# A change to a kernel

A Trainium2 kernel in raw Bass. Each change is traced through the code before it is run; then its result is given, and at the end why.

## The inputs

From the reference program:

~~~python
D_MODEL = 1024
BATCH = 1
SEQ = 512
DEPTH = 1
GRID_W = 64
CTX_LEN = 256
N_MIXERS = 2
N_A_LAYERS = (DEPTH + N_MIXERS - 1) // N_MIXERS
N_B_LAYERS = DEPTH // N_MIXERS
POOL_WINDOWS = (2, 4, 8, 16)
POOL_GROUPS = 4
POOL_GROUP_DIM = D_MODEL // POOL_GROUPS
NA_HEADS = 16
NA_HEAD_DIM = D_MODEL // NA_HEADS
WIN_H = 8
WIN_W = 16
COL_BAND = 2 * WIN_W
D_FF = 2816
CONV_W = 3
ADA_CHUNKS = 6
EPS = 1e-6
NEG_INF = -1e30
DEPTH_2 = 2
N_GDN_LAYERS = (DEPTH_2 + N_MIXERS - 1) // N_MIXERS
N_GLA_LAYERS = DEPTH_2 // N_MIXERS
CHUNK = 64
CONV_K = 4
GDN_HEADS = 8
GDN_DK = 128
GDN_DV = 256
GDN_KEY = GDN_HEADS * GDN_DK
GDN_VAL = GDN_HEADS * GDN_DV
GDN_QKV = 2 * GDN_KEY + GDN_VAL
GDN_IN = GDN_QKV + GDN_VAL + 2 * GDN_HEADS
GLA_HEADS = 4
GLA_DK = 128
GLA_DV = 256
GLA_KEY = GLA_HEADS * GLA_DK
GLA_VAL = GLA_HEADS * GLA_DV
GLA_RANK = 16
GLA_GATE_NORM = 16.0
GLA_IN = 2 * GLA_KEY + 2 * GLA_VAL + GLA_RANK
DEEP_ALPHA = (2.0 * DEPTH_2) ** 0.25
LN_EPS = 1e-5
RMS_EPS = 1e-6
def setup_inputs(seed=0):
    out = dict(first_inputs(seed))
    for name, value in second_inputs(seed + 1).items():
        if name != "x":
            out[name + "_2"] = value
    return out
def setup_inputs(seed=0):
    import zlib
    import numpy as np
    out = dict(_drawn_inputs(seed))
    spreads = {}
    factors = {'mix_pre_g': 3.259,
     'mix_post_g': 3.391,
     'ffn_pre_g': 2.707,
     'ffn_post_g': 3.387,
     'ffn_conv_b': 6.656,
     'gdn_norm_w_2': 8.0,
     'gla_b_gk_2': 6.773,
     'gla_norm_w_2': 8.0}
    for name, (base, spread) in spreads.items():
        noise = np.random.default_rng([zlib.crc32(name.encode()), seed]).standard_normal(out[name].shape)
        drawn = base * np.exp(spread * noise) if base else spread * noise
        out[name] = __import__('jax').numpy.asarray(drawn.astype(out[name].dtype))
    for name, factor in factors.items():
        out[name] = (out[name] * factor).astype(out[name].dtype)
    return out
~~~

## The kernel

This version passes the check below. Parts that the changes do not touch are left out, as marked.

~~~python
import concourse.bass as bass
from concourse import mybir
from concourse.alu_op_type import AluOpType as ALU
from contextlib import ExitStack
P = 128
T, D = 512, 1024
TT, KD = T // P, D // P
DFF = 2816
FC = DFF // P
POOL_GROUPS, POOL_WINDOWS = 4, (2, 4, 8, 16)
GDIM = D // POOL_GROUPS
BAND = P + 16
H, DK, DV = 8, 128, 256
# ... lines 14 to 45 left out
def build(nc, a, out, debug=None):
# ... lines 47 to 50 left out
    TMP = 1280
# ... lines 52 to 61 left out
    ident = at("ident", CONST, [P])
# ... lines 63 to 124 left out
    tinv = at("tinv", XRES0, [TT, H, P])
    turned_inv = at("turned_inv", TMP, [2, H, P])
# ... lines 127 to 161 left out
    with ExitStack() as ctx:
        ps = ctx.enter_context(nc.psum_tensor("ps", [P, 8, 512], f32))
        made = {}
        def S(name):
            if name not in made:
                made[name] = ctx.enter_context(nc.semaphore(name))
            return made[name]
# ... lines 169 to 173 left out
        def bank2(b):
            return ps[:, b:b + 2, :].rearrange("p b n -> p (b n)")
# ... lines 176 to 179 left out
        def tok(i):
            return slice(i * P, (i + 1) * P)
# ... lines 182 to 187 left out
        def act_slot(k, cols=slice(0, T)):
# ... lines 189 to 207 left out
        def _(sp):
# ... lines 209 to 229 left out
            sp.dma_start(ident[:], a["consts"][:, 0:P]).then_inc(S("ident_in"), 16)
# ... lines 231 to 268 left out
            sp.dma_start(diag[:].rearrange("p r c -> p (r c)"), diag_in.rearrange("b q r c -> (b q) (r c)")).then_inc(S("diag_read"), 16)
# ... lines 270 to 275 left out
            for b in range(4):
                sp.dma_start(diag_block(tinv, b), row_order(diag_out[b])).then_inc(S("diag_read"), 16)
# ... lines 278 to 294 left out
            for half in range(2):
                c = slice(half * 512, half * 512 + 512)
# ... lines 297 to 300 left out
        def _(pool):
# ... lines 302 to 310 left out
            def low(u, s, hi, lo):
                pool.wait_ge(hi_done, u + 1)
                for n in range(0, UNIT, UNIT // 4):
                    part = slice(n, n + UNIT // 4)
# ... lines 315 to 330 left out
            nc.gpsimd.memset(tinv[:], 0.0).then_inc(S("tinv_zero"), 1)
# ... lines 332 to 341 left out
        def _(act):
            def high(u, s, nth, w=None, used=None):
# ... lines 344 to 346 left out
                nc.scalar.activation(wh[:, s if w is None else w, :], raw[:, s, :], ACT.Copy).then_inc(hi_done, 1)
# ... lines 348 to 350 left out
            def high_end(u, hi):
                act.wait_ge(raw_full[u % 2], (u // 2 + 1) * 16)
                nc.scalar.activation(hi, raw[:, u % 2, :], ACT.Copy).then_inc(hi_done, 1)
# ... lines 354 to 367 left out
            def parts_high(stage, tt, b):
                act.wait_ge(S("turned"), (stage + 1) * TT + tt + 1)
                nc.scalar.activation(xth[:, :, tt * P:(tt + 1) * P],
                                     bank2(b).rearrange("p (k n) -> p k n", n=P), ACT.Copy).then_inc(S("parts_hi"), 1)
# ... lines 372 to 412 left out
            for tt in range(TT):
                nc.scalar.activation(xn[:, tt, :], xres[:, tt, :], ACT.Copy, scale=stat[:, 0, tt:tt + 1]).then_inc(S("xn_done"), 1)
            for cb in range(KD):
                act.wait_ge(S("pool_mm"), POOL_GROUPS + cb + 1)
                act.wait_ge(S("cols_done"), 4)
                nc.scalar.activation(pooled[:, cb, :], ps[:, 4 + cb % 4, :], ACT.Copy).then_inc(S("pooled_done"), 1)
            act.wait_ge(S("mods_done"), 2)
            act.wait_ge(S("pooled_done"), KD)
            for cb in range(KD):
                nc.scalar.activation(pooled[:, cb, :], pooled[:, cb, :], ACT.Copy, scale=mod_cols[:, SC1, cb:cb + 1])\
                    .then_inc(S("pooled_done"), 1)
            def norm_square(what, tt):
                act.wait_ge(S("y_mm") if what == "y" else S("x1_done"), tt + 1)
                square_sum(junk[:], bank2(4 + 2 * (tt % 2)) if what == "y" else xres[:, tt, :],
# ... lines 427 to 429 left out
            def norm_scale(tt):
                act.wait_ge(S("inverse_done"), 2 + NORM_ORDER.index(("u", tt)))
                act.wait_ge(S("pool_mm"), POOL_GROUPS + KD)
                nc.scalar.activation(xn[:, tt, :], xres[:, tt, :], ACT.Copy, scale=stat[:, 2, tt:tt + 1]).then_inc(S("xn_done"), 1)
# ... lines 434 to 451 left out
            nc.scalar.activation(ada_part[:, 1, :], ps[:, 1, :], ACT.Copy).then_inc(S("ada_summed"), 1)
# ... lines 453 to 460 left out
            nc.scalar.activation(pooled[:, :, 2 * P:3 * P], bank2(4).rearrange("p (k n) -> p k n", n=P), ACT.Copy).then_inc(S("pooled_written"), 1)
            act.wait_ge(S("mods_done"), 5)
            act.wait_ge(S("pooled_written"), TT)
            for k in range(0, KD, 2):
# ... lines 465 to 467 left out
                nc.scalar.activation(xth[:, k, :], pooled[:, k, :], ACT.Copy).then_inc(S("pooled_done"), 1)
                act.wait_ge(S("pooled_written"), TT + k // 2 + 1)
                nc.scalar.activation(xth[:, k + 1, :], pooled[:, k + 1, :], ACT.Copy).then_inc(S("pooled_done"), 1)
# ... lines 471 to 473 left out
            def conv_middle(i, s, sub):
                chunk = i * 2 + sub + s * FC
# ... lines 476 to 481 left out
                nc.scalar.activation(conv_out[:, s, sub, :], ps[:, 2 * s + sub, :], ACT.Identity,
                                     scale=conv_taps[:, 0, ds(chunk + 2 * FC, 1)],
                                     bias=conv_taps[:, 1, ds(chunk + 2 * FC, 1)]).then_inc(S("conv_mid"), 1)
# ... lines 485 to 514 left out
            for tt in range(TT):
                act.wait_ge(S("proj_mm"), tt + 1)
                square_sum(junk_f[:], bank2(2 * tt), stat[:, 3, tt:tt + 1])
# ... lines 518 to 526 left out
            row(alog_dt[:, 1, :], a["gdn_dt_bias_2"][0], "alog_in")
            def high_gin(n):
                high(U_GIN + n, (U_GIN + n) % 2, (U_GIN + n) // 2, w_slot(U_GIN + n))
            def conv_first(n, sub):
                piece = 2 * n + sub
                if sub == 0:
                    act.wait_ge(S("qkv_half"), n + 1)
                else:
                    act.wait_ge(w_used, U_GIN + n + 1)
                if n >= 9:
                    act.wait_ge(S("v_turned"), 2 * (n - 8))
                act.wait_ge(S("conv_silu"), max(piece - 1, 0))
                act.wait_ge(S("cols_done"), 3)
                ch = (8, 0, 16)[min(n // 4, 2)] + 2 * (n % 4 if n < 8 else n - 8) + sub
                nc.scalar.activation(conv_v[:, sub, :], ps[:, piece_bank(piece), :], ACT.Copy,
                                     scale=gdn_taps[:, 3, ch:ch + 1]).then_inc(S("tap3"), 1)
            def silu(n, sub):
                act.wait_ge(S("qkv_conv"), 2 * n + sub + 1)
                dst = qkt[:, 1 - n // 4, 2 * (n % 4) + sub, :] if n < 8 else conv_v[:, sub, :]
                nc.scalar.activation(dst, conv_v[:, sub, :], ACT.Silu).then_inc(S("conv_silu"), 1)
            def square(n):
                act.wait_ge(S("conv_silu"), 2 * n + 2)
                nc.scalar.activation(squares[:, n], qkt[:, 1 - n // 4, 2 * (n % 4):2 * (n % 4) + 2, :], ACT.Square).then_inc(S("sq_done"), 1)
            def sums_copy(n):
                act.wait_ge(S("ss_mm"), 2 * n + 1)
                nc.scalar.activation(sum_rows[:], ps[:, 6, :], ACT.Copy).then_inc(S("sums_copied"), 1)
# ... lines 553 to 565 stand in the diff
                if level == 6:
                    nc.scalar.activation(prods[i % 2][64:128, :, 0:64], p1[64:128, :, 0:64], ACT.Copy).then_inc(S("prod_done"), 1)
                else:
                    nc.scalar.activation(prods[i % 2][:, :, 0:32], p1[:, :, 0:32], ACT.Copy).then_inc(S("prod_done"), 1)
            def w_copy(i):
                act.wait_ge(S("w_mm"), i)
                nc.scalar.activation(w_neg[:, i], bank2(4 + 2 * (i % 2)).rearrange("p (h n) -> p h n", n=P), ACT.Copy, scale=-1.0)\
                    .then_inc(S("w_done"), 1)
            act.wait_ge(S("ba_mm"), 1)
            act.wait_ge(S("parts_lo"), 1 * TT)
            nc.scalar.activation(ba_cols[:], ps[:, 3, :], ACT.Copy).then_inc(S("ba_exp"), 1)
            conv_first(0, 0)
            act.wait_ge(S("ba_ready"), 1)
            nc.scalar.activation(ba_tmp[:, 0], ba_tmp[:, 0], ACT.Exp, scale=-1.0).then_inc(S("ba_exp"), 1)
            nc.scalar.activation(ba_tmp[:, 2], ba_tmp[:, 2], ACT.Exp).then_inc(S("ba_exp"), 1)
            act.wait_ge(S("ba_exp"), 3)
            nc.scalar.activation(ba_tmp[:, 2], ba_tmp[:, 2], ACT.Ln, bias=1.0).then_inc(S("ba_exp"), 1)
            act.wait_ge(S("alog_in"), 48)
            nc.scalar.activation(alog_dt[:, 0, :], alog_dt[:, 0, :], ACT.Exp).then_inc(S("ba_exp"), 1)
            silu(0, 0)
            conv_first(0, 1)
            high_gin(2)
            silu(0, 1)
            square(0)
            conv_first(1, 0)
            silu(1, 0)
# ... lines 592 to 605 left out
            sums_copy(0)
            decay(0)
            decay(1)
            second(2)
            square(2)
            root(scal[:, RKI, :, 0:4])
            first(3)
            decay(2)
            decay(3)
            second(3)
            square(3)
            first(4)
            sums_copy(1)
            root(scal[:, RKI, :, 4:8])
            for n in range(4, 8):
                if n > 4:
                    first(n)
                second(n)
                square(n)
            first(8)
            second(8)
            sums_copy(2)
            first(9)
            second(9)
            root(scal[:, QS].rearrange("p t h -> p (t h)"))
# ... lines 631 to 644 stand in the diff
            silu(12, 0)
# ... lines 646 to 659 stand in the diff
            silu(14, 0)
            second(14)
            conv_first(15, 0)
            for i in (2, 3):
                w_copy(i)
            silu(15, 0)
            second(15)
            for h in range(H):
                act.wait_ge(S("o_mm"), h + 1)
                square_sum(junk_o[:], ps[:, 4 + h % 2, 0:DV], coef[:, 0, 0, h:h + 1])
                act.wait_ge(S("kv_mm"), h + 1)
                nc.scalar.activation(val[:, 0, h, :], ps[:, 4 + h % 2, 0:DV], ACT.Copy).then_inc(S("o_copied"), 1)
            for n in range(H, TT * H + 1):
                if n < TT * H:
                    i, h = n // H, n % H
                    act.wait_ge(S("o_mm"), n + 1)
                    if i < TT - 1:
                        act.wait_ge(S("kv_mm"), n + 1)
                    nc.scalar.activation(val[:, i, h, :], ps[:, 4 + n % 2, DV:2 * DV], ACT.Copy).then_inc(S("o_copied"), 1)
                if n > H:
                    i, h = (n - 1) // H, (n - 1) % H
                    act.wait_ge(S("o_joined"), n - H)
                    square_sum(junk_o[:], val[:, i, h, :], coef[:, 0, i, h:h + 1])
            root(coef[:, 1].rearrange("p t h -> p (t h)"))
            def output_scale(h):
                act.wait_ge(S("coef_done"), 1)
                for tt in range(TT):
                    sc = nc.scalar.activation(val[:, tt, h, :], val[:, tt, h, :], ACT.Copy, scale=coef[:, 3, tt, h:h + 1])
# ... lines 688 to 696 left out
            def gated_high(p):
                act.wait_ge(S("og_done"), p + 1)
                nc.scalar.activation(ogt_h[:, p, :], ps[:, 4 + p % 4, :], ACT.Copy).then_inc(S("ogt_hi"), 1)
# ... lines 700 to 729 left out
            nc.scalar.activation(gk_low[:], ps[:, 2, :], ACT.Copy).then_inc(S("gk_low_done"), 1)
            def qk_unit(j):
# ... lines 732 to 735 left out
                nc.scalar.activation(dst, ps[:, 2 * (j % 2):2 * (j % 2) + 2, :], ACT.Copy,
# ... lines 737 to 751 left out
            def value_pair(p, tt):
                dst = (vg if p < LIN_V // 2 else gg)[:, tt, 2 * (p % (LIN_V // 2)):2 * (p % (LIN_V // 2)) + 2, :]
                nc.scalar.activation(dst.rearrange("p h n -> p (h n)"), ps[:, tt, :], ACT.Copy if p < LIN_V // 2 else ACT.Silu)\
                    .then_inc(S("lv_done"), 1)
            for j in range(LIN_V + LIN_GATE):
# ... lines 757 to 763 left out
                if j == 1:
                    act.wait_ge(S("kd_turned"), LH)
                    for h in range(LH):
                        nc.scalar.activation(kd_tok[:, h], ps[:, 4 + h, :].rearrange("p (t n) -> p t n", n=P), ACT.Copy)\
# ... lines 768 to 791 left out
            nc.scalar.activation(wh_last[:], raw[:, (UNITS - 1) % 2, :], ACT.Copy).then_inc(hi_done, 1)
            layer_norm_sums(TT)
        @block.vector
        def _(v):
# ... lines 796 to 810 left out
            def parts_low(stage, tt, b):
                v.wait_ge(S("parts_hi"), stage * TT + tt + 1)
                cols = slice(tt * P, (tt + 1) * P)
                V.tensor_tensor(xtl[:, :, cols], bank2(b).rearrange("p (k n) -> p k n", n=P),
# ... lines 815 to 824 left out
            V.tensor_copy(pool_scale_row[:], bank2(2)).then_inc(S("vec_done"), 1)
            v.wait_ge(S("vec_mm"), 2)
            V.tensor_copy(post1_row[:], bank2(0)).then_inc(S("vec_done"), 1)
# ... lines 828 to 852 left out
            def add_mixed(tt):
                y = bank2(4 + 2 * (tt % 2))
# ... lines 855 to 857 left out
            def turned_out(tt):
                v.wait_ge(S("turned"), tt + 1)
                V.tensor_copy(pooled[:, :, tt * P:(tt + 1) * P],
                              bank2(4 + 2 * (tt % 2)).rearrange("p (k n) -> p k n", n=P)).then_inc(S("pooled_written"), 1)
# ... lines 862 to 866 left out
            def scale_weights(part):
                v.wait_ge(S("pool_in"), 32)
                v.wait_ge(S("vec_done"), 2)
                g = slice(2 * part, 2 * part + 2)
# ... lines 871 to 888 left out
            V.tensor_tensor(g1_row[:], bank2(2), post1_row[:], ALU.mult).then_inc(S("mods_done"), 1)
# ... lines 890 to 923 left out
            def up_taps(i, s, sub):
                chunk = i * 2 + sub + s * FC
                src, dst = ps[:, 2 * s + sub, :], conv_out[:, s, sub, :]
                v.wait_ge(S("conv_mid"), i * 4 + 2 * s + sub + 1)
                V.scalar_tensor_tensor(dst[:, 1:T], src[:, 0:T - 1], conv_taps[:, 0, ds(chunk, 1)], dst[:, 1:T],
                                       ALU.mult, ALU.add).then_inc(S("conv_left"), 1)
                v.wait_ge(S("conv_left"), i * 4 + 2 * s + sub + 1)
                V.scalar_tensor_tensor(dst[:, 0:T - 1], src[:, 1:T], conv_taps[:, 1, ds(chunk, 1)], dst[:, 0:T - 1],
# ... lines 932 to 974 left out
            V.tensor_tensor(g2_row[:], bank2(6), post2_row[:], ALU.mult).then_inc(S("mods_done"), 1)
# ... lines 976 to 992 left out
            for tt in range(TT):
                inv_root(stat[:, 3, tt:tt + 1], D, EPS, 3 * TT + tt + 1)
                V.scalar_tensor_tensor(f_scaled[:, tt, :], bank2(2 * tt), stat[:, 3, tt:tt + 1], g2_row[:],
# ... lines 996 to 1035 left out
            def key_factors(half):
                roots[0] += 1
                v.wait_ge(S("root_done"), roots[0])
                hs = slice(4 * half, 4 * half + 4)
# ... lines 1040 to 1050 left out
                nn.then_inc(S("neg_done"), 1)
            def substitute(first, last):
                for j in range(first, last - 1, -1):
                    n = 31 - j
                    prod = outer[:, 0:j * n].rearrange("p (r c) -> p r c", c=n)
                    done = 2 * (30 - j) + 1
                    v.wait_ge(S("diag_done"), done)
                    V.tensor_tensor(prod, diag[:, 0:j, j:j + 1].broadcast_to([P, j, n]), diag[:, j:j + 1, j + 1:32].broadcast_to([P, j, n]),
                                    ALU.mult).then_inc(S("diag_done"), 1)
                    v.wait_ge(S("diag_done"), done + 1)
                    V.tensor_tensor(diag[:, 0:j, j + 1:32], diag[:, 0:j, j + 1:32], prod, ALU.add).then_inc(S("diag_done"), 1)
            def attention(c):
                i, g = cell(c)
                v.wait_ge(S("kq_mm"), c + 1)
                for h in range(4 * g, 4 * g + 4):
                    at_ = V.scalar_tensor_tensor(attn[:, i, h, :], ps[:, cell_bank(16 + c), (h % 4) * P:(h % 4 + 1) * P],
                                                 scal[:, RK, i, h:h + 1], attn[:, i, h, :], ALU.mult, ALU.mult)
                at_.then_inc(S("attn_done"), 1)
            def values(h, half):
                v.wait_ge(S("v_turned"), 2 * h + half + 1)
                if h == 0:
                    v.wait_ge(S("ss_mm"), 5)
                V.tensor_tensor(val[:, 2 * half:2 * half + 2, h, :], ps[:, 3, :].rearrange("p (t n) -> p t n", n=DV),
                                scal[:, RKI, 2 * half:2 * half + 2, h:h + 1].broadcast_to([P, 2, DV]), ALU.mult).then_inc(S("val_done"), 1)
            def level_5(i):
                v.wait_ge(S("yy_mm"), 4 * (i // 2) + i % 2 + 1)
# ... lines 1077 to 1082 stand in the diff
                V.tensor_copy(tinv[0:64, i, :, 64:128], y[0:64, :, 64:128]).then_inc(S("y_done"), 1)
            def keys_in(i):
                v.wait_ge(S("ktok_mm"), i + 1)
                V.tensor_tensor(prods[i % 2][:], bank2(4 + 2 * (i % 2)).rearrange("p (h n) -> p h n", n=P),
                                scal[:, KEG, i, :].unsqueeze(2).broadcast_to([P, H, P]), ALU.mult).then_inc(S("kin_done"), 1)
            def keys_decayed(i):
                v.wait_ge(S("ktok_mm"), i + 1)
                V.tensor_tensor(qkt[:, 1, :, tok(i)], bank2(4 + 2 * (i % 2)).rearrange("p (h n) -> p h n", n=P),
                                scal[:, KDS, i, :].unsqueeze(2).broadcast_to([P, H, P]), ALU.mult).then_inc(S("kdec_done"), 1)
            def solved_values(h):
                v.wait_ge(S("u_mm"), h + 1)
                V.tensor_tensor(val[:, :, h, :], bank2(solve_bank(h)).rearrange("p (t n) -> p t n", n=DV),
                                scal[:, VSC, :, h:h + 1].broadcast_to([P, TT, DV]), ALU.mult).then_inc(S("u_done"), 1)
            v.wait_ge(S("masks_in"), 64)
            V.tensor_scalar(mask_add[:], tri[:], -1.0, 1e30, ALU.add, ALU.mult).then_inc(S("gates_ready"), 1)
            ba = ps[:, 6, 64:128].rearrange("p (t n) -> p t n", n=2 * H)
            v.wait_ge(S("ba_turned"), 1)
            v.wait_ge(S("alog_in"), 48)
            V.tensor_tensor(ba_tmp[:, 1], ba[:, :, H:2 * H], alog_dt[:, 1, :].unsqueeze(1).broadcast_to([P, TT, H]), ALU.add)\
                .then_inc(S("ba_z"), 1)
            V.tensor_copy(ba_tmp[:, 0], ba[:, :, 0:H]).then_inc(S("ba_z"), 1)
            v.wait_ge(S("ba_z"), 2)
            V.scalar_tensor_tensor(ba_tmp[:, 2], ba_tmp[:, 1], -1.0, ba_tmp[:, 1], ALU.mult, ALU.min).then_inc(S("ba_ready"), 1)
            taps(0, 0)
            v.wait_ge(S("ba_exp"), 5)
            V.tensor_scalar(ba_tmp[:, 0], ba_tmp[:, 0], 1.0, None, ALU.add).then_inc(S("ba_z"), 1)
# ... lines 1109 to 1150 left out
            v.wait_ge(S("diag_read"), 16)
# ... lines 1152 to 1163 left out
            substitute(11, 10)
            taps(8, 1)
            attention(1)
            attention(2)
            values(0, 0)
            values(0, 1)
            taps(9, 0)
            substitute(9, 8)
            taps(9, 1)
            query_sums()
            attention(3)
            attention(4)
            values(1, 0)
            substitute(7, 6)
            values(1, 1)
            taps(10, 0)
            substitute(5, 1)
            attention(5)
            roots[0] += 1
            v.wait_ge(S("root_done"), roots[0])
            step(V.reciprocal(scal[:, QA], scal[:, QS]))
            step(V.tensor_scalar(scal[:, QS], scal[:, QA], KEY_SCALE, None, ALU.mult))
            step(V.scalar_tensor_tensor(scal[:, QA], scal[:, QA], KEY_SCALE * KEY_SCALE / DV, scal[:, QA], ALU.mult, ALU.mult))
            taps(10, 1)
            attention(6)
# ... lines 1189 to 1198 stand in the diff
            level_6(0)
            level_6(1)
            taps(12, 1)
            keys_in(1)
            keys_decayed(1)
# ... lines 1204 to 1213 stand in the diff
            level_6(2)
            level_6(3)
            taps(14, 1)
            keys_in(2)
            keys_decayed(2)
            keys_in(3)
            values(6, 0)
            values(6, 1)
            taps(15, 0)
            for h in range(4):
                solved_values(h)
            taps(15, 1)
            for h in range(4, 7):
                solved_values(h)
            def new_state(i, h):
                n = i * H + h
                v.wait_ge(S("kv_mm"), n + 1)
                kv = ps[:, 6 + n % 2, 0:DV]
                if i == 0:
                    V.tensor_copy(state[:, h, :], kv).then_inc(S("s_done"), 1)
                else:
                    V.scalar_tensor_tensor(state[:, h, :], state[:, h, :], scal[:, GL, i, h:h + 1], kv, ALU.mult, ALU.add)\
                        .then_inc(S("s_done"), 1)
            def join_outputs(i, h):
                n = i * H + h
# ... lines 1239 to 1278 left out
            def layer_norm(stage, name, summed, banks, split=None, halved=None):
                def residual(tt):
                    v.wait_ge(S("proj_mm"), stage * TT + tt + 1)
                    V.scalar_tensor_tensor(xres[:, tt, :], xres[:, tt, :], ALPHA, bank2(banks[tt]), ALU.mult, ALU.add,
# ... lines 1283 to 1285 left out
                def residual_halves(tt):
                    for half in range(2):
                        c = slice(half * 512, half * 512 + 512)
# ... lines 1289 to 1302 left out
                def scale(tt):
                    inverse(mv[:, tt, 1:2])
                    own("ln_step")
                    for c in (slice(0, 512), slice(512, D)) if tt == halved else (slice(0, D),):
# ... lines 1307 to 1338 left out
            def merge(item):
                mask = (ident[:] if item == 0 else masks[:, item - 1, :]).bitcast(u32).unsqueeze(1).broadcast_to([P, TT, P])
# ... lines 1341 to 1408 left out
        def _(pe):
            X = nc.tensor
            def turn(o, x, n=P):
                return X.transpose(o, x, ident[0:n, 0:n])
            def keep_busy(n, b):
                for _ in range(n):
                    X.matmul(ps[:, b, 0:256], ones[:, 0:1].broadcast_to([P, P]), group_rows[:, 0:1].broadcast_to([P, 256]),
# ... lines 1416 to 1420 left out
            turn(ps[:, 6, 0:62], rows[0:62, 0, :], 62)
            turn(ps[:, 7, 16:16 + 4 * FC], rows[0:4 * FC, 1, :], 4 * FC)
            turn(ps[:, 7, 16 + 4 * FC:16 + 8 * FC], rows[0:4 * FC, 2, :], 4 * FC)
            turn(ps[:, 7, 16 + 8 * FC:16 + 8 * FC + P], rows[:, 3, :]).then_inc(S("rows_turned"), 1)
            def ada_unit(j, n, b):
                u, o = 4 * j + n, slice((n % 2) * UC, (n % 2 + 1) * UC)
# ... lines 1427 to 1429 left out
                for k in range(KD):
                    c = 32 * (k % 4)
                    mm = X.matmul(ps[c:c + 32, b + n // 2, o], c_col[:, k:k + 1].broadcast_to([P, 32]), ada[:, u % ADA_SLOTS, k, :],
                                  start=(k < 4), stop=(k >= 4))
                mm.then_inc(S("ada_used"), 1)
            def mod_col(j, b, half):
                pe.wait_ge(S("ada_summed"), 2 * j + half + 1)
                for k in range(4):
                    n = 4 * half + k
                    for c in range(0, P, 32):
                        mm = X.matmul(ps[c:c + 32, b, n:n + 1], ada_part[:, half, k * P + c:k * P + c + 32], group_rows[:, 0:1],
# ... lines 1441 to 1443 left out
            def mod_row(j, b):
                for half in range(2):
                    pe.wait_ge(S("ada_summed"), 2 * j + half + 1)
                    mm = X.matmul(ps[:, b + half, :], group_rows[:, 0:1].broadcast_to([P, P]), ada_part[:, half, :], start=True, stop=True)
                mm.then_inc(S("mod_mm"), 1)
            def pool_block(cb):
                if cb >= 4:
                    pe.wait_ge(S("pooled_done"), cb - 3)
                for tt in range(TT):
# ... lines 1453 to 1455 left out
                    mm = X.matmul(ps[:, 4 + cb % 4, c0:c0 + nc_], xn[:, tt, cb * P:(cb + 1) * P],
                                  pool_band[:, cb // 2, tt, 0:nc_], start=(tt == 0), stop=(tt == TT - 1), skip_group_check=True)
                mm.then_inc(S("pool_mm"), 1)
            def mixed(tt):
                if tt >= 2:
                    pe.wait_ge(S("x1_done"), tt - 1)
                for g in range(POOL_GROUPS):
# ... lines 1463 to 1465 left out
                    for k in range(2):
                        mm = X.matmul(ps[:, 4 + 2 * (tt % 2) + g // 2, (g % 2) * GDIM:(g % 2 + 1) * GDIM],
                                      pooled[:, 2 * g + k, tt * P:(tt + 1) * P], pool_w[:, g, k, :], start=(k == 0), stop=(k == 1))
                mm.then_inc(S("y_mm"), 1)
            def turn_tile(x, b):
                for k in range(KD):
                    mm = turn(ps[:, b + k // 4, (k % 4) * P:(k % 4 + 1) * P], x[:, k * P:(k + 1) * P])
# ... lines 1473 to 1481 left out
            for r, b in ((0, 2), (32, 0)):
                for half in range(2):
                    mm = X.matmul(ps[:, b + half, :], ones[r:r + 1, 0:1].broadcast_to([1, P]), vec_rows[r:r + 1, half * 512:half * 512 + 512],
# ... lines 1485 to 1490 left out
            for g in range(POOL_GROUPS):
                for tt in range(TT):
                    c0, nc_ = band_start(tt), band_cols(tt)
                    mm = X.matmul(ps[:, 4 + g, c0:c0 + nc_], ones[:, 0:1].broadcast_to([P, P]), pool_band[:, g, tt, 0:nc_],
# ... lines 1495 to 1542 left out
            def col_chunk(slot, sub, o, split=None, cols=slice(0, T), release=0):
                whk = wh[:, slot, :].rearrange("p (k n) -> p k n", n=UC)
                wlk = wl[:, slot, :].rearrange("p (k n) -> p k n", n=UC)
                c = slice(sub * P, (sub + 1) * P)
# ... lines 1547 to 1566 left out
            for half in range(2):
                mm = X.matmul(ps[:, 6 + half, :], ones[:, 0:1].broadcast_to([P, P]), g2_acc[:, half * 512:half * 512 + 512], start=True, stop=True)
# ... lines 1569 to 1571 left out
            def down_unit(u0, n, lh, ll, ready, turn_done, banks_read=None, between=None):
                def product(u, tt, half, kk):
# ... lines 1574 to 1576 left out
                    c = slice(half * 512, half * 512 + 512)
                    return mm3(ps[:, 2 * tt + half, :], lh(k, tt), ll(k, tt), whk[:, kk, c], wlk[:, kk, c],
                               k == 0, k == 2 * n - 1)
                for u in range(n - 2):
# ... lines 1581 to 1593 left out
                    elif u == 0 and between:
# ... lines 1595 to 1620 left out
            def first_unit(u, stage, turn_done, narrow_half, halfway=None):
                slot = w_slot(u)
                def quarter(sub, part, release=0):
                    cols = slice(part * 256, part * 256 + 256)
# ... lines 1625 to 1644 left out
            def narrow(b, w, part):
                cols = slice(part * 256, part * 256 + 256)
                for kk in range(0, KD, 4):
                    for x in (xth, xtl):
                        for c in range(4):
                            mm = X.matmul(ps[32 * c:32 * c + 32, b, cols], w[:, kk + c, :], x[:, kk + c, cols].bitcast(f32),
# ... lines 1651 to 1661 left out
            def turn_gates(mm):
                mm.then_inc(S("qkv_half"), 1)
                pe.wait_ge(S("ba_exp"), 1)
                for tt in range(TT):
                    o = 2 * H * (TT + tt)
                    mm = X.matmul(ps[:, 6, o:o + 2 * H], ba_cols[:, tok(tt)], group_sum[:], start=True, stop=True)
                mm.then_inc(S("ba_turned"), 1)
            def chunk(n, sub, *between, end=()):
                piece = 2 * n + sub
                if sub == 0:
                    pe.wait_ge(unit_split, U_GIN + n + 1)
                reused = piece - 3 if piece < 2 * GIN_QK else piece - 2
                if reused > 0:
                    pe.wait_ge(S("qkv_conv"), reused)
                mm = col_chunk(w_slot(U_GIN + n), sub, ps[:, piece_bank(piece), :],
                               lambda k: [step() for at_k, step in between if at_k == k])
                mm.then_inc(S("qkv_half") if sub == 0 else w_used, 1)
                for step in end:
                    step()
            def sums(n):
# ... lines 1682 to 1689 left out
                for u in range(first, last + 1):
                    j = (u - first) // 2
                    for sub in range(2):
                        c = 2 * (u % 2) + sub
                        mm = X.matmul(ps[32 * c:32 * c + 32, 6, :], one_col[:, 32 - j:64 - j], squares[:, u, sub, :],
                                      start=(j == 0), stop=(u + 2 > last))
                mm.then_inc(S("ss_mm"), 1)
            def turn_sums(n):
                pe.wait_ge(S("sums_copied"), n + 1)
                for tt in range(TT):
                    mm = turn(ps[:, 6, tok(tt)], sum_rows[:, tok(tt)])
                mm.then_inc(S("ss_mm"), 1)
            def gc_row(c):
# ... lines 1703 to 1707 left out
                for h in range(4 * g, 4 * g + 4):
                    mm = X.matmul(ps[:, cell_bank(c), (h % 4) * P:(h % 4 + 1) * P], scal[:, GLOG, i, h:h + 1].broadcast_to([P, P]), tri[:],
                                  start=True, stop=True)
                mm.then_inc(S("gcrow_mm"), 1)
            def keys_keys(c):
# ... lines 1713 to 1718 left out
                for h in range(4 * g, 4 * g + 4):
                    mm = X.matmul(ps[:, cell_bank(8 + c), (h % 4) * P:(h % 4 + 1) * P], qkt[:, 1, h, tok(i)], qkt[:, 1, h, tok(i)],
                                  start=True, stop=True)
                mm.then_inc(S("kk_mm"), 1)
            def keys_queries(c):
                i, g = cell(c)
                if c < 3:
                    pe.wait_ge(S("neg_done"), c + 6)
                else:
                    pe.wait_ge(S("attn_done"), c - 2)
                pe.wait_ge(S("conv_silu"), 4 * g + 12)
                for h in range(4 * g, 4 * g + 4):
                    mm = X.matmul(ps[:, cell_bank(16 + c), (h % 4) * P:(h % 4 + 1) * P], qkt[:, 1, h, tok(i)], qkt[:, 0, h, tok(i)],
                                  start=True, stop=True)
                mm.then_inc(S("kq_mm"), 1)
            def turn_values(h, half):
                pe.wait_ge(S("conv_silu"), 16 + 2 * h + 2)
                if h or half:
                    pe.wait_ge(S("val_done"), 2 * h + half)
                if h == H - 1:
                    pe.wait_ge(S("u_done"), 6)
                for tt in (2 * half, 2 * half + 1):
                    for sub in range(2):
                        o = (tt % 2) * DV + sub * P
                        mm = turn(ps[:, 3, o:o + P], conv_v[:, sub, tok(tt)])
# ... lines 1744 to 1772 stand in the diff
                    o = head2(4 + 2 * (i % 2), h)
                    if level == 6:
                        mm = X.matmul(o[64:128, 0:64], neg[0:64, i, h, 64:128], turned_inv[0:64, i % 2, h, 0:64], start=True, stop=True)
                    else:
                        for r in (slice(0, 64), slice(64, 128)):
                            k = slice(r.start, r.start + 32)
                            mm = X.matmul(o[r, 0:32], neg[k, i, h, r], turned_inv[k, i % 2, h, 0:32], start=True, stop=True)
                mm.then_inc(S("p1_mm"), 1)
            def level_second(i, level):
                n = 4 * (i // 2) + i % 2 + (3 if level == 6 else 1)
                pe.wait_ge(S("prod_done"), n)
                for h in range(H):
                    o = head2(4 + 2 * (i % 2), h)
                    if level == 6:
                        mm = X.matmul(o[0:64, 64:128], prods[i % 2][64:128, h, 0:64], tinv[64:128, i, h, 64:128], start=True, stop=True)
                    else:
                        for r in (slice(0, 64), slice(64, 128)):
                            m, n = slice(r.start, r.start + 32), slice(r.start + 32, r.stop)
                            mm = X.matmul(o[m, n], prods[i % 2][r, h, 0:32], tinv[r, i, h, n], start=True, stop=True)
                mm.then_inc(S("yy_mm"), 1)
            def turn_keys_of(i):
                pe.wait_ge(S("y_done"), 4 * (i // 2) + i % 2 + 3)
                for h in range(H):
                    mm = turn(head2(4 + 2 * (i % 2), h), qkt[:, 1, h, tok(i)])
                mm.then_inc(S("ktok_mm"), 1)
            def key_weights(i):
                pe.wait_ge(S("kin_done"), i)
                pe.wait_ge(S("kdec_done"), 1 if i == 1 else 3)
                for h in range(H):
                    mm = X.matmul(head2(4 + 2 * (i % 2), h), prods[i % 2][:, h, :], tinv[:, i, h, :], start=True, stop=True)
                mm.then_inc(S("w_mm"), 1)
            def solve_values(h):
                b = solve_bank(h)
                pe.wait_ge(S("val_done"), max(2 * h + 2, 14 if h == 5 else 0))
                if h < 2:
                    pe.wait_ge(S("w_done"), 2 + h)
                elif h < 5:
                    pe.wait_ge(S("u_done"), h - 1)
                elif h < H - 1:
# ... lines 1812 to 1814 left out
                for i in range(TT):
                    mm = X.matmul(ps[:, b + i // 2, (i % 2) * DV:(i % 2 + 1) * DV], tinv[:, i, h, :], val[:, i, h, :], start=True, stop=True)
                mm.then_inc(S("u_mm"), 1)
            def do(f, *args):
                return lambda: f(*args)
            def both(f, i, *level):
                return lambda: (f(i, *level), f(i + 1, *level))
            first_unit(U_GIN, 0, turn_x2, beta_gate, turn_gates)
            glog = scal[:, GLOG].rearrange("p t h -> p (t h)")
            def gate_sums():
                pe.wait_ge(S("glog_done"), 1)
                pe.wait_ge(S("masks_in"), 64)
                pe.wait_ge(S("prepared"), 1)
                X.matmul(ps[:, 7, 64:96], tri[:], glog, start=True, stop=True)
                X.matmul(ps[:, 7, 96:128], ones[:, 0:1].broadcast_to([P, P]), glog, start=True, stop=True).then_inc(S("gc_mm"), 1)
            chunk(1, 0, (3, gate_sums))
            chunk(1, 1, (3, do(gc_row, 0)), (6, do(gc_row, 1)))
            chunk(2, 0, (3, do(gc_row, 2)), (6, do(gc_row, 3)))
            chunk(2, 1, (3, do(gc_row, 4)), (4, do(sums, 0)), (6, do(gc_row, 5)), end=[do(turn_sums, 0)])
            chunk(3, 0, (3, do(gc_row, 6)), (6, do(gc_row, 7)))
            chunk(3, 1, (3, do(keys_keys, 0)), (6, do(keys_keys, 1)))
            chunk(4, 0, (3, do(keys_keys, 2)), (6, do(keys_keys, 3)))
            chunk(4, 1, (2, do(sums, 1)), (4, do(keys_keys, 4)), (6, do(turn_sums, 1)))
            chunk(5, 0, (3, do(keys_keys, 5)), (6, do(keys_keys, 6)))
            chunk(5, 1, (3, do(keys_keys, 7)))
            chunk(6, 0)
            chunk(6, 1)
            chunk(7, 0)
            chunk(7, 1)
            chunk(8, 0, (3, do(keys_queries, 0)), (6, do(keys_queries, 1)))
            chunk(8, 1, (3, do(keys_queries, 2)), end=[do(sums, 2)])
            chunk(9, 0, end=[do(turn_values, 0, 0)])
# ... lines 1847 to 1859 stand in the diff
                  end=[do(solve_values, h) for h in range(3, 7)])
            def read_state(i, h):
                m = (i - 1) * H + h
                if m < 3:
                    pe.wait_ge(S("u_done"), H)
                else:
                    pe.wait_ge(S("vn_done"), m - 2)
                pe.wait_ge(S("w_done"), i)
                pe.wait_ge(S("s_done"), m + 1)
                X.matmul(ps[:, m % 3, 0:DV], w_neg[:, i, h, :], state[:, h, :], start=True, stop=True).then_inc(S("vs_mm"), 1)
            def outputs(i, h):
                n = i * H + h
                if n < 2:
                    pe.wait_ge(S("u_done"), 5)
                elif n - 2 < H:
                    pe.wait_ge(S("o_copied"), n - 1)
                else:
                    pe.wait_ge(S("o_joined"), n - 1 - H)
                o = ps[:, 4 + n % 2, :]
                if i == 0:
                    pe.wait_ge(S("u_done"), h + 1)
                    pe.wait_ge(S("attn_done"), 8)
                    X.matmul(o[:, 0:DV], attn[:, i, h, :], val[:, i, h, :], start=True, stop=True).then_inc(S("o_mm"), 1)
                else:
                    pe.wait_ge(S("vn_done"), n - H + 1)
                    X.matmul(o[:, 0:DV], qkt[:, 0, h, tok(i)], state[:, h, :], start=True, stop=True)
                    X.matmul(o[:, DV:2 * DV], attn[:, i, h, :], val[:, i, h, :], start=True, stop=True).then_inc(S("o_mm"), 1)
                if i < TT - 1:
                    if n >= 2:
                        pe.wait_ge(S("s_done"), n - 1)
                    pe.wait_ge(S("kdec_done"), max(i, 1) + 1)
                    X.matmul(ps[:, 6 + n % 2, 0:DV], qkt[:, 1, h, tok(i)], val[:, i, h, :], start=True, stop=True).then_inc(S("kv_mm"), 1)
            for h in range(3):
                outputs(0, h)
            turn_values(7, 0)
            outputs(0, 3)
            turn_values(7, 1)
# ... lines 1897 to 1906 left out
            def token_unit(slot, j, midway=None):
                whk = wh[:, slot, :].rearrange("p (k n) -> p k n", n=2 * UC)
                wlk = wl[:, slot, :].rearrange("p (k n) -> p k n", n=2 * UC)
                for tt in range(TT):
# ... lines 1911 to 1914 left out
                    elif j % 2 == 0:
                        pe.wait_ge(S("lv_done"), TT * (j // 2 - 1) + tt + 1)
                    c = slice(tt * P, (tt + 1) * P)
# ... lines 1918 to 1922 left out
                    elif j % 2:
                        mm.then_inc(S("lv_mm"), 1)
            def turn_outputs(h):
# ... lines 1926 to 1928 left out
                for k in range(2):
                    for tt in range(TT):
                        mm = turn(ps[:, 4 + 2 * (h % 2) + k, tok(tt)], val[:, tt, h, k * P:(k + 1) * P])
# ... lines 1932 to 1957 left out
            for h in range(LH):
                X.matmul(ps[:, 4 + h, :], gk_up[:, h * DK:(h + 1) * DK], gk_low[:], start=True, stop=True).then_inc(S("gk_mm"), 1)
# ... lines 1960 to 1966 left out
            def turn_keys():
                pe.wait_ge(S("lev_merged"), 1)
                pe.wait_ge(S("kd_scaled"), 1)
                for h in range(LH):
                    for tt in range(TT):
                        mm = turn(ps[:, 4 + h, tt * P:(tt + 1) * P], kd_chan[:, h, tt * P:(tt + 1) * P])
                    mm.then_inc(S("kd_turned"), 1)
            for j in range(LIN_V + LIN_GATE):
# ... lines 1975 to 1985 left out
                for h in range(LH):
                    for tt in range(TT):
                        early, late = slice(tt * P, tt * P + 64), slice(tt * P + 64, (tt + 1) * P)
                        if j < LEVELS - 1:
                            for s in range(0, P, 32):
                                b32 = slice(tt * P + s, tt * P + s + 32)
                                mm = X.matmul(ps[s:s + 32, 4 + h, b32], (kg if j == 0 else zg)[:, h, b32], (qg if j == 0 else zg)[:, h, b32],
                                              start=True, stop=True)
                        elif j == LEVELS - 1:
                            for a in (tt * P, tt * P + 64):
                                s = a % P
                                mm = X.matmul(ps[s:s + 32, 4 + h, a + 32:a + 64], zg[:, h, a:a + 32], zg[:, h, a + 32:a + 64], start=True, stop=True)
                        else:
                            mm = X.matmul(ps[0:64, 4 + h, late], zg[:, h, early], zg[:, h, late], start=True, stop=True)
                mm.then_inc(S("lev_mm"), 1)
            for tt in range(TT - 1):
# ... lines 2002 to 2005 left out
                for h in range(LH):
                    n = tt * LH + h
                    X.matmul(ps[:, n // 2, (n % 2) * DV:(n % 2 + 1) * DV], kd_tok[:, h, tt, :], vg[:, tt, h, :], start=True, stop=True)\
                        .then_inc(S("lkv_mm"), 1)
            def outputs_of(tt):
                if tt >= 1:
                    pe.wait_ge(S("st_done"), tt * LH)
                for h in range(LH):
                    c = slice(tt * P, (tt + 1) * P)
                    o = ps[:, O_BANK[tt] + h // 2, (h % 2) * DV:(h % 2 + 1) * DV]
                    mm = X.matmul(o, attn_g[:, h, c], vg[:, tt, h, :], start=True, stop=(tt == 0))
                    if tt >= 1:
                        mm = X.matmul(o, bg[:, h, c], states[:, tt - 1, h, :], start=False, stop=True)
                    mm.then_inc(S("lo_mm"), 1)
            def out_product(u, tt):
# ... lines 2021 to 2026 left out
                for half in range(2):
                    c = slice(half * 512, half * 512 + 512)
# ... lines 2029 to 2095 left out
~~~

## The check

Each version is built for the chip and then run in the instruction-level simulator with its race detector on. The run must end, and the outputs must be finite and agree with the reference within bounds. A version can fail by a data race, a semaphore race, a deadlock, NaN or inf, wrong values, a read of memory that it has not written, or a refusal by the build. The simulator fills memory that was never written with NaN and refuses most reads of bytes that still belong to an earlier tile.

## Change 1, to the kernel above

~~~diff
--- before.py
+++ after.py
@@ -553,13 +553,6 @@
             def decay(i):
                 act.wait_ge(S("dec_diff"), 2 * i + 2)
                 nc.scalar.activation(attn[:, i], attn[:, i], ACT.Exp).then_inc(S("dec_exp"), 1)
-            def turned_copy(i, level):
-                act.wait_ge(S("x0_mm"), 4 * (i // 2) + i % 2 + 1 + (2 if level == 6 else 0))
-                x0 = bank2(4 + 2 * (i % 2)).rearrange("p (h n) -> p h n", n=P)
-                if level == 6:
-                    nc.scalar.activation(turned_inv[0:64, i % 2, :, 0:64], x0[0:64, :, 0:64], ACT.Copy).then_inc(S("yt_done"), 1)
-                else:
-                    nc.scalar.activation(turned_inv[0:96, i % 2, :, 0:32], x0[0:96, :, 0:32], ACT.Copy).then_inc(S("yt_done"), 1)
             def prod_copy(i, level):
                 act.wait_ge(S("p1_mm"), 4 * (i // 2) + i % 2 + 1 + (2 if level == 6 else 0))
                 p1 = bank2(4 + 2 * (i % 2)).rearrange("p (h n) -> p h n", n=P)
@@ -631,14 +624,10 @@
             first(10)
             second(10)
             conv_first(11, 0)
-            for i in (0, 1):
-                turned_copy(i, 5)
             silu(11, 0)
             for i in (0, 1):
                 prod_copy(i, 5)
             second(11)
-            for i in (0, 1):
-                turned_copy(i, 6)
             conv_first(12, 0)
             for i in (0, 1):
                 prod_copy(i, 6)
@@ -646,14 +635,10 @@
             second(12)
             w_copy(1)
             conv_first(13, 0)
-            for i in (2, 3):
-                turned_copy(i, 5)
             silu(13, 0)
             for i in (2, 3):
                 prod_copy(i, 5)
             second(13)
-            for i in (2, 3):
-                turned_copy(i, 6)
             conv_first(14, 0)
             for i in (2, 3):
                 prod_copy(i, 6)
@@ -1077,6 +1062,16 @@
                 y = bank2(4 + 2 * (i % 2)).rearrange("p (h n) -> p h n", n=P)
                 V.tensor_copy(tinv[0:32, i, :, 32:64], y[0:32, :, 32:64])
                 V.tensor_copy(tinv[64:96, i, :, 96:128], y[64:96, :, 96:128]).then_inc(S("y_done"), 1)
+            def turned_5(i):
+                v.wait_ge(S("diag_read"), 16 * 5)
+                if i >= 2:
+                    v.wait_ge(S("p1_mm"), 4)
+                V.transpose(turned_inv[0:32, i % 2, :, 0:32], tinv[0:32, i, :, 0:32])
+                V.transpose(turned_inv[64:96, i % 2, :, 0:32], tinv[64:96, i, :, 64:96]).then_inc(S("yt_done"), 1)
+            def turned_6(i):
+                y = bank2(4 + 2 * (i % 2)).rearrange("p (h n) -> p h n", n=P)
+                V.transpose(turned_inv[32:64, i % 2, :, 0:32], y[0:32, :, 32:64])
+                V.transpose(turned_inv[32:64, i % 2, :, 32:64], tinv[32:64, i, :, 32:64]).then_inc(S("yt_done"), 1)
             def level_6(i):
                 v.wait_ge(S("yy_mm"), 4 * (i // 2) + i % 2 + 3)
                 y = bank2(4 + 2 * (i % 2)).rearrange("p (h n) -> p h n", n=P)
@@ -1189,10 +1184,15 @@
             attention(7)
             values(2, 0)
             values(2, 1)
+            V.memset(turned_inv[0:32, :, :, 32:64], 0.0)
+            turned_5(0)
+            turned_5(1)
             taps(11, 0)
             taps(11, 1)
             level_5(0)
+            turned_6(0)
             level_5(1)
+            turned_6(1)
             values(3, 0)
             values(3, 1)
             taps(12, 0)
@@ -1204,10 +1204,14 @@
             keys_decayed(0)
             values(4, 0)
             values(4, 1)
+            turned_5(2)
+            turned_5(3)
             taps(13, 0)
             taps(13, 1)
             level_5(2)
+            turned_6(2)
             level_5(3)
+            turned_6(3)
             values(5, 0)
             values(5, 1)
             taps(14, 0)
@@ -1744,29 +1748,17 @@
                 mm.then_inc(S("v_turned"), 1)
             def head2(b, h):
                 return ps[:, b + h // 4, (h % 4) * P:(h % 4 + 1) * P]
-            def turn_inverse(i, level):
-                b = 4 + 2 * (i % 2)
-                if level == 6:
-                    pe.wait_ge(S("y_done"), 4 * (i // 2) + i % 2 + 1)
-                else:
-                    pe.wait_ge(S("diag_read"), 16 * 5)
+            def level_first(i, level):
+                if level == 5:
                     if i == 0:
                         pe.wait_ge(S("attn_done"), 8)
                     elif i == 1:
                         pe.wait_ge(S("mean_done"), 1 + 2 * TT + TT + 3)
                         pe.wait_ge(S("gc_exp"), 3)
-                    elif i == 2:
-                        pe.wait_ge(S("kdec_done"), 2)
                     else:
-                        pe.wait_ge(S("w_done"), 1)
-                for h in range(H):
-                    if level == 6:
-                        mm = turn(head2(b, h)[0:64, 0:64], tinv[0:64, i, h, 0:64], 64)
-                    else:
-                        for r in (slice(0, 32), slice(64, 96)):
-                            mm = X.matmul(head2(b, h)[r, 0:32], tinv[r, i, h, r], ident[r, r], start=True, stop=True)
-                mm.then_inc(S("x0_mm"), 1)
-            def level_first(i, level):
+                        pe.wait_ge(S("kdec_done"), i - 1)
+                        if i == TT - 1:
+                            pe.wait_ge(S("w_done"), 1)
                 n = 4 * (i // 2) + i % 2 + (3 if level == 6 else 1)
                 pe.wait_ge(S("yt_done"), n)
                 for h in range(H):
@@ -1847,13 +1839,13 @@
             chunk(9, 1, (3, do(turn_values, 0, 1)), (6, do(turn_sums, 2)), end=[do(keys_queries, 3)])
             chunk(10, 0, (3, do(keys_queries, 4)), (6, do(turn_values, 1, 0)), end=[do(turn_values, 1, 1)])
             chunk(10, 1, (3, do(keys_queries, 5)), (6, do(keys_queries, 6)), end=[do(keys_queries, 7)])
-            chunk(11, 0, (6, do(turn_values, 2, 0)), end=[do(turn_values, 2, 1), both(turn_inverse, 0, 5)])
+            chunk(11, 0, (6, do(turn_values, 2, 0)), end=[do(turn_values, 2, 1)])
             chunk(11, 1, (4, both(level_first, 0, 5)), end=[both(level_second, 0, 5)])
-            chunk(12, 0, (3, both(turn_inverse, 0, 6)), (6, do(turn_values, 3, 0)), end=[do(turn_values, 3, 1), both(level_first, 0, 6)])
+            chunk(12, 0, (6, do(turn_values, 3, 0)), end=[do(turn_values, 3, 1), both(level_first, 0, 6)])
             chunk(12, 1, (4, both(level_second, 0, 6)), end=[both(turn_keys_of, 0)])
-            chunk(13, 0, (6, do(key_weights, 1)), (7, do(turn_values, 4, 0)), end=[do(turn_values, 4, 1), both(turn_inverse, 2, 5)])
+            chunk(13, 0, (6, do(key_weights, 1)), (7, do(turn_values, 4, 0)), end=[do(turn_values, 4, 1)])
             chunk(13, 1, (4, both(level_first, 2, 5)), end=[both(level_second, 2, 5)])
-            chunk(14, 0, (3, both(turn_inverse, 2, 6)), (6, do(turn_values, 5, 0)), end=[do(turn_values, 5, 1), both(level_first, 2, 6)])
+            chunk(14, 0, (6, do(turn_values, 5, 0)), end=[do(turn_values, 5, 1), both(level_first, 2, 6)])
             chunk(14, 1, (4, both(level_second, 2, 6)), end=[both(turn_keys_of, 2)])
             chunk(15, 0, (6, do(turn_values, 6, 0)), end=[do(turn_values, 6, 1), both(key_weights, 2)])
             chunk(15, 1, (1, do(solve_values, 0)), (3, do(solve_values, 1)), (5, do(solve_values, 2)),
~~~

### Trace

1. Hunks in the diff's order.
- ACT: `turned_copy` removed (read PSUM banks 4..7, wrote `turned_inv`, waited `x0_mm`, incremented `yt_done`).
- ACT stream: four pairs of `turned_copy` calls removed.
- Vector: `turned_5` (reads `tinv`, writes `turned_inv`) and `turned_6` (reads PSUM and `tinv`, writes `turned_inv`) added; both increment `yt_done`.
- Vector stream: a memset of `turned_inv[0:32, :, :, 32:64]` and the eight calls inserted.
- PE: `turn_inverse` and `x0_mm` removed; its bank waits move into `level_first(i, 5)`, with changed `kdec_done` values.
- PE schedule: the `turn_inverse` steps dropped from chunks 11 to 14.

2. Is the algebra kept? Level 5 formerly gave the transposes of `tinv[r, i, h, r]` for r = 0:32 and 64:96, in columns 0:32. `turned_5` writes `turned_inv[0:32, ..., 0:32]` from `tinv[0:32, i, :, 0:32]`, and `[64:96, ..., 0:32]` from `tinv[64:96, i, :, 64:96]`. `level_first(i, 5)` reads `turned_inv[k, i % 2, h, 0:32]` with k = 0:32 and 64:96, exactly those blocks.
Level 6 formerly transposed [[A, Y], [0, B]]. The result needed is [[A^T, 0], [Y^T, B^T]]. A^T stays from `turned_5`, the zero block comes from the memset, Y^T is `y[0:32, :, 32:64]` transposed into rows 32:64, and B^T is `tinv[32:64, i, :, 32:64]`. All of `turned_inv[0:64, i % 2, h, 0:64]`, which level 6 reads, has a writer. `level_6` was already to write only `[0:64, 64:128]`, so nothing else of the removed copies is needed.

3. Are the transposes legal? The Trainium skill's VectorE page says that the DVE transposes independent 32×32 blocks. Every operand is 32 partitions by 8 blocks of 32 columns, so each head is one block and no cross-block transpose is required. Starts are 0, 32 and 64, all quadrant starts. The PSUM operand is a read, which VectorE may do, and outputs are in SBUF. `turned_6` moves from quadrant 0 to quadrant 1. The instruction has one tensor input, so the two-input quadrant hazard does not arise. The skill does not state how the builder takes a 3-D pattern here; that stays a small risk of refusal.

4. `yt_done` counts. Vector order is `turned_5(0)`=1, `turned_5(1)`=2, `turned_6(0)`=3, `turned_6(1)`=4, then 5, 6, 7, 8 for i = 2, 3. `level_first` waits n = `4 * (i // 2) + i % 2 + (3 if level == 6 else 1)`: 1, 2, 3, 4, 5, 6, 7, 8. They agree, and a single engine increments.

5. Is `tinv` ready on Vector and on PE? `turned_5` waits `diag_read` for 80 = 16 + 4·16, the full increment of every block DMA. PE lost that direct wait, but `yt_done` follows it, so `level_second` reading `tinv[r, i, h, n]` is ordered through Vector. The lost `y_done` wait is replaced likewise: `level_5(i)` precedes `turned_6(i)` in the strict FIFO of VectorE, and level 6 on PE waits for `yt_done`. Thus the read of `tinv[64:128, i, h, 64:128]` comes after both copies. `turn_keys_of` still waits for `y_done` at 3, 4, 7, 8, and the `y_done` increments are unchanged.

6. Does `turned_6` have a same-engine read-after-write? It takes Y from PSUM, not from the `tinv` cells that `level_5` just wrote. The `tinv[32:64, i, :, 32:64]` block is written by DMA only. The fence problem of the DRAIN is thereby avoided.

7. PSUM reuse by `level_first(i, 6)`. It writes rows 64:128 of banks 4,5 or 6,7 while Vector might still read `y`. The wait for `yt_done` 3 (or 4) follows both reads on Vector; closed. While `turned_6(0)` reads banks 4,5, PE is past `level_second(0, 5)` by `yy_mm` 1, and its next write there is this same guarded one.

8. The changed bank waits: is `kdec_done` 1 too low for i = 2? Banks 4,5 then hold keys of tile 0, read by `keys_decayed(0)`. The Vector order is `keys_decayed(1)` first and `keys_decayed(0)` second, so a value of 1 covers only tile 1. Taken alone this would be a PSUM conflict. However `level_first(2, 5)` also waits for `yt_done` 5, from `turned_5(2)`, which stands after `keys_decayed(0)`, `values(4, 0)` and `values(4, 1)`. The bank reads are finished by then. For i = 3, `kdec_done` 2 and `w_done` 1 cover `keys_decayed(1)` and `w_copy(1)` on banks 6,7. For i = 0 and 1 the old waits `attn_done` 8, `mean_done` and `gc_exp` are kept.

9. Is `turned_inv` overwritten early in the second round? `turned_5(2)` writes slot 0, last read by `level_first(0, 6)`; slot 1 is last read by `level_first(1, 6)`. The `p1_mm` increments run (0,5), (1,5), (0,6), (1,6), so the wait for 4 covers both. `turned_6(0)` touches only rows 32:64, which level 5 does not read. The zero block is never rewritten by the printed lines, so one memset serves both rounds.

10. Deadlock, first round. Vector reaches `turned_5(0)` after `values(2, 1)`, which needs `v_turned` 6 from the end of `chunk(11, 0)`. The `diag_read` 80 increments follow `substitute(5, 1)`, already passed on Vector; the SP waits are left out, but PE stood at the same wait after the same chunk. PE starts `chunk(11, 1)`, piece 23, on `qkv_conv` 21, then waits for `yt_done` 1 at k = 4. ACT does `silu(11, 0)` after `taps(11, 0)`, then `prod_copy(0, 5)` on `p1_mm` 1. `level_second(0, 5)` comes after the `w_used` increment, and `level_5(0)` follows `taps(11, 1)`. PE needs `yt_done` 3 only at the end of `chunk(12, 0)`. No cycle.

11. Deadlock, second round. `turned_5(2)` follows `values(4, 1)`, fed by `turn_values(4, 1)` at the end of `chunk(13, 0)`; PE needs `yt_done` 5 in `chunk(13, 1)`. `turned_6(2)` follows `level_5(2)` and `yy_mm` 5, and PE needs `yt_done` 7 at the end of `chunk(14, 0)`. The same shape closes.

12. Does the memset hit an earlier tenant of `TMP`? The other placements there are left out. Vector has by then passed `v_turned` 6, so PE through `chunk(11, 0)` and ACT through `silu(10, 1)` (`conv_silu` 22) are ordered before it. Only DMA reads awaiting `diag_read` 80 are not, since the memset stands before that wait in `turned_5(0)`. Whether `diag` lies in that space is in unprinted lines; no printed line shows an overlap.

13. Weighing. The riskiest new access is `level_first(2, 5)` overwriting banks 4,5 under the lowered `kdec_done` wait; `pe.wait_ge(S("yt_done"), n)` with n = 5 closes it. Remaining doubts are the memset before the `diag_read` wait and the builder's treatment of the block transposes; neither is a shown fault. The forecast is a pass.

Verdict before the run: it passes the check (chance of passing: 73 in 100).

### Result

The version passed the check. It also gave the right result on a Trainium2 chip.

## Why change 1 passed

A near version failed with a data race:

~~~text
PsumBankConflict: PSUM bank conflict (core 0): PE WRITE(ps) and the earlier Activation READ(ps) both use PSUM bank 6, partitions 0-31, and nothing orders them: the earlier instruction is Activation instruction #294 and engine PE is only synchronized with Activation instructions through #293.
Prior Instruction I-1185 : ACT Activation wait:S[w_mm]>=1 out=[dt.float32@w_neg_101_set+1024:[[4096, 128], [1, 1024]]] in=[dt.float32@ps_set+3072:[[4096, 128], [1, 1024]], 0, -1, 0] func=ActivationFunctionType.Copy  update:S[w_done]++1
[cut]
~~~

From that version to this one:

~~~diff
--- before.py
+++ after.py
@@ -1758,4 +1758,6 @@
                     else:
                         pe.wait_ge(S("kdec_done"), i - 1)
+                        if i == TT - 1:
+                            pe.wait_ge(S("w_done"), 1)
                 n = 4 * (i // 2) + i % 2 + (3 if level == 6 else 1)
                 pe.wait_ge(S("yt_done"), n)
~~~

The riskiest place is the first write of the second round into banks 6 and 7. `key_weights(1)` leaves its product there, and ACT reads it in `w_copy(1)`, which increments `w_done`. In the old kernel `turn_inverse(3, 5)` held PE with `pe.wait_ge(S("w_done"), 1)`. Change 1 removes that function, so `level_first(3, 5)` becomes the next PE writer of these banks.

Its other two waits, `kdec_done` for 2 and `yt_done` for 6, are both raised by Vector. `turned_5(3)` stands before `taps(13, 0)` and waits for nothing that follows `w_copy(1)`. Only the lines `if i == TT - 1:` and `pe.wait_ge(S("w_done"), 1)` order the read before the write.

The near version lacks just these lines. Its message names the reader: input `ps_set+3072` (3072 / 512 = bank 6), 1024 columns, scale -1, output `w_neg`, `w_done`++1, which is `w_copy(1)`. The PE instruction is not named; it is likely a matmul of `level_first(3, 5)`. PE knew ACT only through #293, and the copy is #294. The Trainium skill states the rule: engines sharing a PSUM bank and quadrant must be kept apart by semaphores.

For tile 2, `kdec_done` 1 alone would be weak, but `yt_done` 5 follows `keys_decayed(0)` on Vector.

The trace in hindsight. Step 8 decided it: it names `w_done` 1 as covering `w_copy(1)` on banks 6 and 7, the line that the near version lacks. Step 13 ranks the tile 2 write as riskiest; the near run failed on the bank of tile 3.

One statement is false. Step 6 says the `tinv[32:64, i, :, 32:64]` block "is written by DMA only"; `nc.gpsimd.memset(tinv[:], 0.0)` writes it too, earlier. The finding of step 6 stands.

Step 12 rested on left-out placements in `TMP`, step 10 partly on left-out SP waits. The result settles both for this check, and also the doubt in step 3 whether the builder takes the block transposes. The chip run gave the right result as well.

To carry over. When a removed PE step carried the wait for another engine's read of a PSUM bank, check that the next PE writer of that bank still waits for that reader, for each tile separately. A semaphore now raised by Vector no longer vouches for ACT's reads that Vector's waits do not cover.
